# A change to a kernel

A Trainium2 kernel in Tile. Each change is traced through the code before it is run; then its result is given, and at the end why.

## The inputs

From the reference program:

~~~python
D_MODEL = 1024
BATCH = 1
SEQ = 1024
DEPTH = 1
N_META = 16
GRID_W = 64
HEAD_DIM = 64
BLOCK = 128
A_HEADS = 4
B_HEADS = 8
NA_ROWS_MAX = 8
NA_COLS = 16
C_HEADS = 8
C_KV_HEADS = 2
WINDOW = 128
T5_BUCKETS = 32
T5_MAX_DIST = 128
D_FF = 2816
N_BRANCH = 3
BRANCH_W = 512
A_COLS = 3 * A_HEADS * 2 * HEAD_DIM
B_COLS = 3 * B_HEADS * HEAD_DIM
C_COLS = (C_HEADS + 2 * C_KV_HEADS) * HEAD_DIM
IN_COLS = A_COLS + B_COLS + C_COLS
EPS = 1e-6
NEG = -1e30
kernel_name = "hybrid_gated_diff_natten_swa_encoder"
_drawn_inputs = setup_inputs
def setup_inputs(seed: int = 0) -> dict:
    key = jax.random.key(seed)
    ks = jax.random.split(key, 24)
    f32 = jnp.float32
    D = D_MODEL
    def nrm(k, shape, scale):
        return jax.random.normal(k, shape, f32) * scale
    def gain(k, shape):
        return 1.0 + 0.05 * jax.random.normal(k, shape, f32)
    return {
        "x": nrm(ks[0], (BATCH, SEQ, D), 1.0),
        "meta_tokens": nrm(ks[1], (N_META, D), 1.0),
        "t5_table": nrm(ks[2], (T5_BUCKETS, A_HEADS + C_HEADS), 0.5),
        "norm_ffn1": gain(ks[3], (DEPTH, D)),
        "w_ffn1_in": nrm(ks[4], (DEPTH, D, 2 * D_FF), D ** -0.5),
        "w_ffn1_out": nrm(ks[5], (DEPTH, D_FF, D), D_FF ** -0.5),
        "norm_mix": gain(ks[6], (DEPTH, D)),
        "w_in": nrm(ks[7], (DEPTH, D, IN_COLS), D ** -0.5),
        "lambda_q1": nrm(ks[8], (DEPTH, HEAD_DIM), 0.1),
        "lambda_k1": nrm(ks[9], (DEPTH, HEAD_DIM), 0.1),
        "lambda_q2": nrm(ks[10], (DEPTH, HEAD_DIM), 0.1),
        "lambda_k2": nrm(ks[11], (DEPTH, HEAD_DIM), 0.1),
        "subln_gain": gain(ks[12], (DEPTH, 2 * HEAD_DIM)),
        "natten_rpb": nrm(ks[13], (DEPTH, B_HEADS, 2 * NA_ROWS_MAX - 1, 2 * NA_COLS - 1), 0.5),
        "sink_logits": nrm(ks[14], (DEPTH, C_HEADS), 0.5),
        "w_branch": nrm(ks[15], (DEPTH, N_BRANCH, BRANCH_W, D), BRANCH_W ** -0.5),
        "w_gate": nrm(ks[16], (DEPTH, N_BRANCH, D, D), D ** -0.5),
        "w_out": nrm(ks[17], (DEPTH, D, D), D ** -0.5),
        "norm_ffn2": gain(ks[18], (DEPTH, D)),
        "w_ffn2_in": nrm(ks[19], (DEPTH, D, 2 * D_FF), D ** -0.5),
        "w_ffn2_out": nrm(ks[20], (DEPTH, D_FF, D), D_FF ** -0.5),
        "final_norm": gain(ks[21], (D,)),
    }
def setup_inputs(seed=0):
    import zlib
    import numpy as np
    out = dict(_drawn_inputs(seed))
    spreads = {}
    factors = {'lambda_k1': 8.0,
     'lambda_q2': 8.0,
     'subln_gain': 3.041,
     'sink_logits': 72.43,
     'norm_ffn2': 3.164}
    for name, (base, spread) in spreads.items():
        noise = np.random.default_rng([zlib.crc32(name.encode()), seed]).standard_normal(out[name].shape)
        drawn = base * np.exp(spread * noise) if base else spread * noise
        out[name] = __import__('jax').numpy.asarray(drawn.astype(out[name].dtype))
    for name, factor in factors.items():
        out[name] = (out[name] * factor).astype(out[name].dtype)
    return out
~~~

## The kernel

This version passes the check below. Parts that the changes do not touch are left out, as marked.

~~~python
import math
from contextlib import ExitStack
import concourse.bass as bass
import concourse.tile as tile
from concourse import mybir
from concourse.masks import make_identity
from concourse._compat import with_exitstack
F32 = mybir.dt.float32
F32R = mybir.dt.float32r
AF = mybir.ActivationFunctionType
ALU = mybir.AluOpType
P = 128
D = 1024
S = 1024
NM = 16
NT = S + NM
KT = D // P
DFF = 2816
NHT = DFF // P
EPS = 1e-6
BIG = 1e30
REL_A = 2064
REL_C = 512
REL_M = 160
NVEC = REL_A + REL_C + REL_M
WB = 128
W1 = NT // 4
W2 = S // 4
SLOT = (0, 1, 3, 4, 5, 6, 2)
class Trunk:
    def __init__(self, ctx, tc, a):
        self.ctx, self.tc, self.nc, self.a = ctx, tc, tc.nc, a
        self.rr = 0
    def setup(self):
        nc, tc, ctx, a = self.nc, self.tc, self.ctx, self.a
        self.cp = ctx.enter_context(tc.tile_pool(name="cp", bufs=1))
        self.pp = ctx.enter_context(tc.tile_pool(name="pp", bufs=1, space=bass.MemoryType.PSUM))
        self.dr = ctx.enter_context(tc.tile_pool(name="dr", bufs=1, space=bass.MemoryType.DRAM))
        cp = self.cp
        self.ident = cp.tile([P, P], F32, name="ident")
        make_identity(nc, self.ident)
        self.ones = cp.tile([P, P], F32, name="ones")
# ... lines 43 to 52 stand in the diff
        nc.vector.memset(self.zero16, 0.0)
        self.onec = cp.tile([P, NM], F32, name="onec")
        nc.vector.memset(self.onec, 1.0)
        self.R = cp.tile([P, NT], F32, name="R")
        self.gT = cp.tile([P, 25], F32, name="gT")
        self.g08 = cp.tile([P, 1], F32, name="g08")
        self.lamc = cp.tile([P, 2], F32, name="lamc")
        self.nsink = cp.tile([P, 8], F32, name="nsink")
        self.t15 = cp.tile([P, 8], F32, name="t15")
        self.h1d = self.dr.tile([KT, P, S], F32, name="h1d")
        self.h2t = self.dr.tile([8, P, D], F32, name="h2t")
        self.opd = self.dr.tile([3, 2, 7, P, 4 * W1], F32, name="opd")
        self.actd = self.dr.tile([NHT, P, S], F32, name="actd")
        self.optd = self.dr.tile([3, 2, 7, P, 1024], F32, name="optd")
        self.yd = self.dr.tile([12, P, S], F32, name="yd")
        self.gd = self.dr.tile([3 * KT, P, S], F32, name="gd")
        self.vecd = self.dr.tile([12, NVEC], F32, name="vecd")
        self.repA = self.dr.tile([P, 4 * REL_A], F32, name="repA")
        self.repC = self.dr.tile([P, 8 * (REL_C + REL_M)], F32, name="repC")
        self.rpbd = self.dr.tile([120, WB], F32, name="rpbd")
        self.repB = self.dr.tile([64, 120 * WB], F32, name="repB")
    BANKS = {"d": 1, "s": 3, "t": 3, "o": 1}
    DT = "stdstost"
    def ps(self, tag):
        return self.pp.tile([P, 512], F32, tag="ps_" + tag, name="ps_" + tag, bufs=self.BANKS[tag])
    def psd(self):
        tag = self.DT[self.rr % len(self.DT)]
        self.rr += 1
        return self.ps(tag)
    def copy_r(self, out, in_, scale=1.0):
        self.nc.scalar.activation(out, in_, AF.Copy, scale=scale)
# ... lines 84 to 88 left out
    def wcols(self, w, col, sub=None, raw=None):
        nc, wp = self.nc, self.wp
        if raw is None:
            raw = wp.tile([P, D], F32, tag="wr", name="wr", bufs=1)
# ... lines 93 to 96 left out
        H, L = (self.up.tile([P, 512], F32R, tag=tag, name=tag, bufs=4) for tag in ("wH", "wL"))
# ... lines 98 to 101 left out
    def dense(self, ps, W, XH, XL, c0, n, nk=KT):
        mm = self.nc.tensor.matmul
        order = self.KORD if nk == KT else range(nk)
        for i, k in enumerate(order):
# ... lines 106 to 109 left out
            mm(ps[:, :n], L[:, ks], XH[k][:, c0:c0 + n], start=False, stop=(i == nk - 1))
    pre = {}
    def ahead(self, W, col, chunks, tags):
        for (c0, n), tag in zip(chunks, tags):
            self.pre[col, c0] = ps = self.ps(tag)
            self.dense(ps, W, self.uh, self.ul, c0, n)
    def proj(self, box, col, c0, n):
        ps = self.pre.pop((col, c0), None)
        if ps is None:
            ps = self.dps()
            self.dense(ps, box["W"], self.uh, self.ul, c0, n)
        return ps
    def wfirst(self, col):
        W = self.W0.pop(col, None)
        return self.wcols(self.w_in, col, self.sub_pool) if W is None else W
    def new_u(self):
        self.uh = [self.up.tile([P, NT], F32R, tag=f"uh{k}", name=f"uh{k}") for k in range(KT)]
        self.ul = [self.up.tile([P, NT], F32R, tag=f"ul{k}", name=f"ul{k}") for k in range(KT)]
    def split_u(self, k, h, gcol, c0, n):
        g = self.gT[:, gcol + k:gcol + k + 1]
        self.nc.scalar.activation(self.uh[k][:, c0:c0 + n], h, AF.Copy, scale=g)
# ... lines 131 to 137 stand in the diff
            grp = [blocks[i]]
            while i + len(grp) < len(blocks) and len(grp) < 3 and blocks[i + len(grp)][2] == P and grp[0][2] == P:
                grp.append(blocks[i + len(grp)])
            n = grp[0][2]
            w = n * len(grp)
# ... lines 143 to 160 stand in the diff
        while i < len(blocks):
            b, n = blocks[i][0], blocks[i][2]
            k = 1
            while i + k < len(blocks) and blocks[i + k][2] == n:
                k += 1
            cs = slice(b, b + k)
# ... lines 167 to 175 stand in the diff
        for i, n in enumerate(("norm_ffn1", "norm_mix", "norm_ffn2")):
            nc.scalar.dma_start(out=cs[8 * i:8 * i + 8], in_=a[n][0].rearrange("(k p) -> k p", p=P))
        nc.scalar.dma_start(out=cs[24:25], in_=a["subln_gain"])
        pg = self.psd()
        nc.tensor.transpose(pg[:, :25], cs[:25, :], self.ident[:25, :25])
        nc.vector.tensor_copy(self.gT, pg[:, :25])
        nc.vector.tensor_scalar_mul(self.g08, pg[:, 24:25], 1.0 - 0.2)
    def load_x(self, pool, hT, blocks):
        nc, a = self.nc, self.a
        for b, c0, n in blocks:
            p1, th, tl = self.slot_tags(pool, 1, 6 if b == 8 else b % 7)
            xt = p1.tile([P, D], F32, tag=tl, name="xt")
            src = a["meta_tokens"] if b == 8 else a["x"][0, b * P:(b + 1) * P, :]
            nc.sync.dma_start(out=xt[:n], in_=src)
            for kq in range(2):
                ps = self.psd()
                for k in range(4):
                    nc.tensor.transpose(ps[:, k * n:(k + 1) * n], xt[:n, (4 * kq + k) * P:(4 * kq + k + 1) * P],
                                        self.ident[:n, :n])
                src = ps[:, :4 * n].rearrange("p (k c) -> p k c", c=n)
                dst = hT[:, 4 * kq:4 * kq + 4, c0:c0 + n]
# ... lines 197 to 200 left out
            sq = p1.tile([P, D], F32, tag=th, name="sq0")
            st = pool.tile([P, 2], F32, tag="st", name="st", bufs=4)
            nc.scalar.activation(sq[:n], xt[:n], AF.Square, accum_out=st[:n, 0:1])
            nc.vector.tensor_scalar(out=st[:n, 0:1], in0=st[:n, 0:1], scalar1=1.0 / D, scalar2=EPS,
                                    op0=ALU.mult, op1=ALU.add)
            nc.gpsimd.tensor_tensor(out=st[:n, 1:2], in0=st[:n, 0:1], in1=self.mhalf[:n, 0:1], op=ALU.pow)
            self.rstd_rows(st, [(1, c0, n)], pool)
    BW = 384
    def bias_steps(self, pool):
        nc, a = self.nc, self.a
        def lam():
            lt = pool.tile([P, 4, 64], F32, tag="lt", name="lt")
            for i, n in enumerate(("lambda_q1", "lambda_k1", "lambda_q2", "lambda_k2")):
                nc.gpsimd.dma_start(out=lt[:, i, :], in_=a[n].broadcast_to([P, 64]))
            ls = pool.tile([P, 2], F32, tag="st", name="ls", bufs=4)
            for i in range(2):
                nc.vector.tensor_tensor_reduce(out=lt[:, 2 * i, :], in0=lt[:, 2 * i, :], in1=lt[:, 2 * i + 1, :],
                                               scale=1.0, scalar=0.0, op0=ALU.mult, op1=ALU.add,
                                               accum_out=ls[:, i:i + 1])
            le = pool.tile([P, 2], F32, tag="st", name="le", bufs=4)
            nc.scalar.activation(le, ls, AF.Exp)
# ... lines 222 to 252 left out
        def rpb():
            rt = pool.tile([120, WB], F32, tag="lt", name="rt")
            nc.vector.memset(rt, 0.0)
            nc.gpsimd.dma_start(out=rt[:, 48:79], in_=a["natten_rpb"][0].rearrange("h r c -> (h r) c"))
            nc.vector.tensor_scalar_mul(rt, rt, -1.0)
            nc.gpsimd.dma_start(out=self.rpbd, in_=rt)
# ... lines 259 to 262 left out
    def skew(self, rep, rows, row_w, off, dims):
        src = rep[0:1, 0:1]
        return bass.AP(tensor=src.tensor, offset=src.offset + off, ap=[[row_w - 1, rows]] + [list(d) for d in dims])
    def slot_tags(self, pool, b, i):
        z = self.zmap(b, i)
        if z is None:
# ... lines 269 to 280 left out
    def build_b(self, pool, bt, w, blk, h, gcol, c0, tags):
# ... lines 282 to 289 left out
        for q, t in ((0, b11), (1, b12), (3, b22), (2, b21)):
            hs = slice((q % 2) * w, (q % 2) * w + w)
            rs = slice(c0 + hs.start, c0 + hs.stop)
            for kk in range(4):
                k = kk + 4 * (q // 2)
                nc.vector.scalar_tensor_tensor(
                    out=t[:, kk * w:(kk + 1) * w], in0=h[:, k, hs], scalar=self.gT[:, gcol + k:gcol + k + 1],
                    in1=self.R[:, rs], op0=ALU.mult, op1=ALU.mult)
# ... lines 298 to 301 left out
        t2, t3, t4 = b11, b12, b21
        tt(out=t1, in0=b12, in1=b11, op=ALU.subtract)
        tt(out=t2, in0=b22, in1=t1, op=ALU.subtract)
        tt(out=t3, in0=b22, in1=b12, op=ALU.subtract)
        tt(out=t4, in0=t2, in1=b21, op=ALU.subtract)
        for i, src in ((2, t2), (3, t3), (4, t1), (6, b22), (5, t4)):
# ... lines 308 to 320 left out
    def station(self, pool, srcs, nk=4):
        nc = self.nc
        n = nk * P
        ra = self.up.tile([P, D], F32, tag="wr", name="ra")
        rb = pool.tile([P, D], F32, tag="wr2", name="rb")
        a11, a12, a21, a22 = raw = [r[:, o:o + n] for r in (ra, rb) for o in (0, 512)]
        for t, src in zip(raw, srcs):
            nc.sync.dma_start(out=t.rearrange("p (k c) -> p k c", c=P), in_=src)
        s1 = pool.tile([P, 512], F32, tag="s1", name="s1")[:, :n]
        s2 = pool.tile([P, 512], F32, tag="s2", name="s2")[:, :n]
        tt = nc.gpsimd.tensor_tensor
        def mats(i):
            if i == 0:
                tt(out=s1, in0=a21, in1=a22, op=ALU.add)
                tt(out=s2, in0=s1, in1=a11, op=ALU.subtract)
                tt(out=a21, in0=a11, in1=a21, op=ALU.subtract)
            src = (a11, a12, s2, a21, s1, a22, s2)[i]
            W = self.wsplit(src)
            if i == 2:
                tt(out=s2, in0=a12, in1=s2, op=ALU.subtract)
            return W
        return mats
    def products(self, mats, bts, w, nk, evac, after=None):
        mm = self.nc.tensor.matmul
        for i in range(7):
            H, L = mats(i)
            for b, bt in bts:
# ... lines 348 to 350 left out
                ps = self.psd()[:, :w]
                for x, (ks, (bH, bL), cs) in enumerate(sl):
                    mm(ps, H[:, ks], bH[:, cs], start=(x == 0), stop=False)
                    mm(ps, H[:, ks], bL[:, cs], start=False, stop=False)
                for x, (ks, (bH, bL), cs) in enumerate(sl):
                    mm(ps, L[:, ks], bH[:, cs], start=False, stop=(x == nk - 1))
                evac(b, i, ps)
            if after is not None:
                after(i)
    def vadd(self, out, a, b, op=ALU.add):
        self.nc.vector.tensor_tensor(out=out, in0=a, in1=b, op=op)
    def ffn_in(self, pool, w_in, bt, w, second, emit, after):
        nc = self.nc
        units = [(0, (0,)), (1, (0,)), (0, (1,)), (1, (1,))] + [(j, (0, 1)) for j in range(2, NHT)]
        for x, (j, blks) in enumerate(units):
# ... lines 366 to 395 left out
    def ffn_out(self, bt, w, srcs, build, groups, scratch, cview, done):
        nks = (4, 4, 3)
        for c, nk in enumerate(nks):
# ... lines 399 to 435 left out
    def ffn1(self, hT):
# ... lines 437 to 439 left out
        with tc.tile_pool(name="f1", bufs=1, reuse_waits="tile") as pool:
# ... lines 441 to 443 left out
            self.load_x(pool, hT, [(8, 0, NM)] + [(b, NM + P * b, P) for b in range(4)])
            self.build_b(pool, bt, w, 0, hT[:, :, 0:2 * w], 0, 0, ("oA0", "oT0", "e0"))
            acts = {}
            nxt = [[None] * 7, [None] * 7]
            def second():
                self.load_x(pool, hT, [(b, NM + P * b, P) for b in range(4, 8)])
                self.build_b(pool, bt, w, 1, hT[:, :, 2 * w:4 * w], 0, 2 * w, ("oA1", "oT1", "e1"))
            side = self.bias_steps(pool)
            def emit(j, b, g, u):
# ... lines 453 to 458 left out
                nc.vector.scalar_tensor_tensor(out=o[:, q:q + 2, :].rearrange("p i w -> p (i w)"), in0=g, scalar=0.5,
                                               in1=u, op0=ALU.mult, op1=ALU.mult)
# ... lines 461 to 468 left out
                nc.sync.dma_start(out=dst[:, 3:7, :], in_=t)
            def build(c, b, i, nk):
                return self.load_b(pool, b, i, w, self.opd[c, b, SLOT[i], :, :nk * w], nk)
            def after(i):
                for b in range(2):
                    nxt[b][i] = build(0, b, i, 4)
            self.ffn_in(pool, a["w_ffn1_in"][0], bt, w, second, emit, after)
            def srcs(c, n, nk):
                rows = w1o[8 * c * P:(8 * c + 2 * nk) * P, :].rearrange("(k i p) d -> i p k d", i=2, p=P)
                return [rows[i, :, :, m * P:(m + 1) * P] for m in (n, n + 4) for i in range(2)]
            ssum = pool.tile([P, NT], F32, tag="oA1", name="ssum")
            def square(m):
                if m == 0:
                    nc.scalar.activation(ssum, hT[:, m, :], AF.Square)
                    return
                sq = pool.tile([P, NT], F32, tag=f"oT{m // 4}", name="sq")
                nc.scalar.activation(sq, hT[:, m, :], AF.Square)
                (nc.vector if m % 4 == 3 else nc.gpsimd).tensor_add(ssum, ssum, sq)
            def done(n, b, i):
                if i == 6 and b and n < 3:
                    for m in (n, n + 4):
# ... lines 490 to 495 stand in the diff
            wv, wk = [self.wcols(self.w_in, c) for c in (1024, 512)]
            self.W0 = {1024: wv, 512: wk}
# ... lines 498 to 514 stand in the diff
    QCH = [(NM, 512), (NM + 512, 512)]
    VCH = [(0, 272), (272, 256), (528, 256), (784, 256)]
    def q_steps(self, col, box):
        nc, mp = self.nc, self.mp
        def step(i, c0, n):
            def f():
                if i == 0:
                    box["W"] = self.wcols(self.w_in, col, self.sub_pool)
                    box["q"] = mp.tile([P, 2, S], F32R, tag="q", name="q", bufs=2)
                T = box["q"]
                ps = self.proj(box, col, c0, n)
                t = mp.tile([P, 512], F32, tag="t", name="t", bufs=2)
                nc.vector.scalar_tensor_tensor(out=t, in0=ps, scalar=-0.125, in1=self.R[:, c0:c0 + n],
                                               op0=ALU.mult, op1=ALU.mult)
                cs = slice(c0 - NM, c0 - NM + n)
                self.copy_r(T[0:64, 0, cs], t[0:64])
                self.copy_r(T[64:128, 1, cs], t[64:128])
                self.sub(T[64:128, 0, cs], t[0:64], T[0:64, 0, cs].bitcast(F32))
                self.sub(T[0:64, 1, cs], t[64:128], T[64:128, 1, cs].bitcast(F32))
            return f
        return [step(i, c0, n) for i, (c0, n) in enumerate(self.QCH)]
    def k_steps(self, col, box, kind):
        nc, mp = self.nc, self.mp
        width = 1136 if kind == "C" else NT
        def step(i, c0, n):
            def f():
# ... lines 541 to 550 left out
                nc.vector.tensor_mul(t[:, :n], ps[:, :n], self.R[:, c0:c0 + n])
                if kind == "A":
                    pieces = [(t[:, :n], lambda z: z[:, c0:c0 + n])]
                elif kind == "B":
                    if i == 0:
                        pieces = [(t[:, 0:16], lambda z: z[:, 512:528]), (t[:, 16:272], lambda z: z[:, 0:256])]
                    else:
                        d0 = c0 - NM if i == 1 else c0
                        pieces = [(t[:, :n], lambda z: z[:, d0:d0 + n])]
                else:
                    off = 16 if i == 0 else 0
                    pieces = []
                    for b in (2 * i, 2 * i + 1):
                        pieces.append((t[:, off:off + P], lambda z, b=b: z[:, 144 * b:144 * b + P]))
                        off += P
                    if i == 0:
                        pieces.append((t[:, None, 0:16].broadcast_to([P, 7, 16]),
# ... lines 568 to 582 left out
        return [step(i, c0, n) for i, (c0, n) in enumerate(self.VCH)]
    def v_steps(self, col, box, kind):
        nc, mp = self.nc, self.mp
# ... lines 586 to 600 left out
        def step(i, c0, n):
            def f():
                if i == 0:
                    box["W"] = self.wfirst(col)
                    box["v"] = mp.tile([P, 9, 2 * P], F32R, tag="v", name="v", bufs=2)
                    if kind == "B":
                        box["vs"] = mp.tile([P, 4, 2 * P], F32R, tag="vs", name="vs", bufs=2)
                        box["mv"] = mp.tile([P, NM], F32, tag="mv", name="mv", bufs=1)
# ... lines 609 to 612 left out
                if kind == "B" and i >= 2:
                    nc.vector.tensor_mul(t[:, :n], ps[:, :n], self.R[:, c0:c0 + n])
                    tv = t[:, 256:416].rearrange("p (b c) -> p b c", c=80)
                    nc.vector.tensor_copy(tv[:, :, 0:64], t[:, :256].rearrange("p (b c) -> p b c", c=P)[:, :, 0:64])
                    nc.vector.tensor_copy(tv[:, :, 64:80], box["mv"][:, None, :].broadcast_to([P, 2, NM]))
# ... lines 618 to 625 left out
                nc.vector.tensor_mul(t[:, :n], ps[:, :n], self.R[:, c0:c0 + n])
                if kind == "B" and i == 0:
                    nc.vector.tensor_copy(box["mv"], t[:, 0:NM])
# ... lines 629 to 632 left out
                if i == 0:
                    pm = self.ps("t")
                    nc.tensor.transpose(pm[:NM, 0:P], t[:, 0:NM], self.ident)
                    split(v, pm, slice(8, 9), slice(0, NM), 1)
            return f
        return [step(i, c0, n) for i, (c0, n) in enumerate(self.VCH)]
    def gate_steps(self, br, n, box):
        nc, mp = self.nc, self.mp
        def step(i, c0, w):
            def f():
# ... lines 643 to 647 left out
                nc.vector.tensor_mul(t, ps, self.R[:, c0:c0 + w])
                nc.sync.dma_start(out=self.gd[br * KT + n, :, c0 - NM:c0 - NM + w], in_=t)
            return f
        return [step(i, c0, w) for i, (c0, w) in enumerate(self.QCH)]
    def scores(self, ps, q, s, qs, kh, kl, ks, n, koff=0):
        mm = self.nc.tensor.matmul
        r = slice(64 * s, 64 * s + 64)
        mm(ps[:, :n], q[:, s, qs], kh[:, ks:ks + n], start=True, stop=False)
        mm(ps[:, :n], q[r, s, qs], kl[r, ks:ks + n], start=False, stop=True)
    def ttr(self, out, ps, bias, init, acc):
        self.nc.vector.tensor_tensor_reduce(out=out, in0=ps, in1=bias, scale=1.0, scalar=init, op0=ALU.add,
                                            op1=ALU.min, accum_out=acc)
    def cells(self, lst, rows, n):
        nc, mp = self.nc, self.mp
        pt = self.ps("t")
        for i, src in enumerate(lst):
            nc.tensor.transpose(pt[:rows, i * P:(i + 1) * P], src, self.ident)
        w = len(lst) * P
        pH = mp.tile([P, 512], F32R, tag="pH", name="pH", bufs=2)
        pL = mp.tile([P, 512], F32R, tag="pL", name="pL", bufs=2)
        self.copy_r(pH[:rows, :w], pt[:rows, :w])
        self.sub(pL[:rows, :w], pt[:rows, :w], pH[:rows, :w].bitcast(F32))
        return pH, pL
    pend = None
    def defer(self, f):
# ... lines 673 to 679 stand in the diff
        bq, bk, bv = {}, {}, {}
        proj = self.v_steps(1024 + h * P, bv, "A") + self.k_steps(512 + h * P, bk, "A") + self.q_steps(h * P, bq)
        steps = []
        st = {}
        def table(lo):
            def f():
                tb = mp.tile([P, 1600], F32, tag="tb", name="tb", bufs=2)
                nc.sync.dma_start(out=tb[:, :1424], in_=self.skew(
                    self.repA, P, 4 * REL_A, h * REL_A + 1040 + P * lo - 912, [[1, 1424]]))
                st["tb"], st["lo"] = tb, lo
            return f
        def smax(g, qi):
            def f():
                i = 2 * g + qi
                q, kh, kl = bq["q"], bk["kh"], bk["kl"]
                mx = mp.tile([P, 10], F32, tag="mx", name="mx", bufs=4)
                z = mx[:, 6:8]
                E = []
                for s in range(2):
                    e = mp.tile([P, NT], F32, tag="s", name="s", bufs=5)
                    for ci, (c0, n) in enumerate(((0, 348), (348, 348), (696, 344))):
# ... lines 701 to 703 left out
                        m = 3 * s + ci
                        self.ttr(e[:, c0:c0 + n], ps[:, :n], st["tb"][:, o:o + n],
                                 3e38 if ci == 0 else mx[:, m - 1:m], mx[:, m:m + 1])
                    nc.scalar.activation(e, e, AF.Exp, bias=mx[:, 3 * s + 2:3 * s + 3], scale=-1.0,
                                         accum_out=z[:, s:s + 1])
                    E.append(e)
# ... lines 710 to 713 left out
                nc.vector.scalar_tensor_tensor(out=E[0], in0=E[0], scalar=c[:, 0:1], in1=E[1],
                                               op0=ALU.mult, op1=ALU.add)
                st[qi] = E[0]
            return f
        def av(g, b):
            def f():
                v = bv["v"]
                if b == -1:
                    st["o"] = self.ps("o")
                    lst = [st[qi][:, 0:NM] for qi in range(2)]
                    rows = NM
                else:
                    lst = [st[qi][:, NM + (b + t) * P:NM + (b + t + 1) * P] for t in range(2) for qi in range(2)]
                    rows = P
                pH, pL = self.cells(lst, rows, len(lst))
                o = st["o"]
                def acc():
                    for t in range(len(lst) // 2):
                        kt = 8 if b == -1 else b + t
                        cs = slice(256 * t, 256 * t + 256)
                        first, last = b == -1, b == 6 and t == 1
                        mm = nc.tensor.matmul
                        mm(o[:, :256], v[:rows, kt, 0:P], pH[:rows, cs], start=first, stop=False)
                        mm(o[:, :256], v[:rows, kt, 0:P], pL[:rows, cs], start=False, stop=False)
                        mm(o[:, :256], v[:rows, kt, P:2 * P], pH[:rows, cs], start=False, stop=last)
                self.defer(acc)
            return f
        def norm(g):
            def f():
                self.defer(None)
                o = st["o"]
                sq = mp.tile([P, 256], F32, tag="sq", name="sq", bufs=2)
                nc.scalar.activation(sq, o[:, :256], AF.Square)
# ... lines 747 to 760 stand in the diff
            return f
        for g in range(4):
            if g % 2 == 0:
                steps.append(table(4 if g == 0 else 0))
            steps += [smax(g, 0), smax(g, 1)]
            steps += [av(g, b) for b in (-1, 0, 2, 4, 6)]
            steps.append(norm(g))
        return proj, steps
    def unit_b(self, t):
        nc, mp = self.nc, self.mp
        bq, bk, bv = {}, {}, {}
        proj = (self.v_steps(2560 + t * P, bv, "B") + self.k_steps(2048 + t * P, bk, "B")
                + self.q_steps(1536 + t * P, bq))
        steps = []
        st = {}
        def pos(b):
            return P * b + (NM if b >= 4 else 0)
        def table(s):
            def f():
                h = 2 * t + s
                tb = mp.tile([P, 1600], F32, tag="tb", name="tb", bufs=2)
                f3 = tb[:, :1024].rearrange("p (r y) -> p r y", y=64)
                base = h * 15 * WB + 63
                nc.sync.dma_start(out=f3[0:64, 0:15, :], in_=self.skew(
                    self.repB, 64, 120 * WB, base, [[WB, 15], [1, 64]]))
                nc.sync.dma_start(out=f3[64:128, 1:16, :], in_=self.skew(
                    self.repB, 64, 120 * WB, base, [[WB, 15], [1, 64]]))
                nc.gpsimd.memset(f3[0:64, 15:16, :], BIG)
                nc.gpsimd.memset(f3[64:128, 0:1, :], BIG)
                nc.gpsimd.tensor_tensor(out=f3, in0=f3, in1=self.cmask[:, None, :].broadcast_to([P, 16, 64]),
                                        op=ALU.add)
# ... lines 792 to 796 left out
        def smax(s, rp):
            def f():
                q, kh, kl = bq["q"], bk["kh"], bk["kl"]
                tb = st["tb"]
                if 2 <= rp <= 5:
                    sb = rp - 2
                    p0, nl = pos(sb), 512 - P * sb
                    segs = [(0, nl, 0, tb[:, 1024:1024 + nl]), (nl, NM, 576, self.zero16),
                            (nl + NM, 576 - nl, nl, tb[:, 1024 + nl:1600])]
                    width, cut = 592, (256, 384, 256, 336)[sb]
                elif rp < 2:
                    L = 7 - 2 * rp
                    p0, width, cut = 0, 528, 264
                    segs = [(0, 512, 0, tb[:, L * 64:L * 64 + 512]), (512, NM, 512, self.zero16)]
                else:
                    L = 15 - 2 * rp
                    p0, width, cut = 512, 528, 264
                    segs = [(0, NM, 512, self.zero16), (NM, 512, 0, tb[:, L * 64:L * 64 + 512])]
# ... lines 815 to 818 left out
                for b0, b1 in ((0, cut), (cut, width)):
                    ps = self.ps("s")
                    self.scores(ps, q, s, slice(rp * P, (rp + 1) * P), kh[:, s, :], kl, p0 + b0, b1 - b0)
                    for so, sn, dst, bias in segs:
                        lo, hi = max(so, b0), min(so + sn, b1)
                        if lo >= hi:
                            continue
                        self.ttr(e[:, dst + lo - so:dst + hi - so], ps[:, lo - b0:hi - b0],
                                 bias[:, lo - so:hi - so], 3e38 if np_ == 0 else mx[:, np_ - 1:np_],
                                 mx[:, np_:np_ + 1])
                        np_ += 1
                nc.scalar.activation(e[:, :width], e[:, :width], AF.Exp, bias=mx[:, np_ - 1:np_], scale=-1.0,
# ... lines 831 to 835 left out
        def av(s, g, part):
            def f():
# ... lines 838 to 848 left out
                if g in (0, 3):
# ... lines 850 to 858 left out
                    else:
                        pH, pL = self.cells([e[:, 512:528] for e in (e0, e1)], NM, 2)
                        acc(v[:NM, 8, vc], pH[:NM, :256], pL[:NM, :256], None, full, False, True)
# ... lines 862 to 880 left out
        def fin(s, g):
            def f():
                o = st["o"]
                r, x = slice(64 * s, 64 * s + 64), slice(64 - 64 * s, 128 - 64 * s)
                tmp = mp.tile([P, 256], F32, tag="sq", name="tmp", bufs=2)
# ... lines 886 to 890 left out
        for s in range(2):
            steps.append(table(s))
            for g in range(4):
                steps += [smax(s, 2 * g), smax(s, 2 * g + 1)]
                steps += [av(s, g, part) for part in range(3)]
                steps.append(fin(s, g))
        return proj, steps
    def unit_c(self, t, shared):
        nc, mp = self.nc, self.mp
# ... lines 900 to 909 left out
        def table():
            tb0 = mp.tile([P, 1600], F32, tag="tb", name="tb", bufs=2)
            tb = tb0[:, :1376].rearrange("p (h c) -> p h c", c=688)
            for i in range(2):
                h = 2 * t + i
                b = h * w
                for d0, n, off in ((0, P, b + 128), (144, P, b + 256), (288, P, b + 384),
                                   (416, P, b + 256), (544, NM, b + REL_C + 144), (560, P, b + 384)):
                    nc.sync.dma_start(out=tb[:, i, d0:d0 + n], in_=self.skew(self.repC, P, 8 * w, off, [[1, n]]))
                nc.gpsimd.tensor_scalar_mul(tb[:, i, P:P + NM], self.onec, self.t15[:, h:h + 1])
                nc.gpsimd.memset(tb[:, i, 272:288], BIG)
            st["tb"] = tb
        def smax(j):
            def f():
# ... lines 924 to 930 left out
                for i in range(2):
# ... lines 932 to 935 left out
                    nc.scalar.activation(e[:, i, :n], e[:, i, :n], AF.Exp, bias=mx[:, i:i + 1], scale=-1.0,
# ... lines 937 to 939 left out
                nc.scalar.activation(mx[:, 4:6], mx[:, 2:4], AF.Exp)
# ... lines 941 to 946 left out
        def av(j):
            def f():
# ... lines 949 to 952 left out
                blocks = [(b, 144 * (b - max(j - 1, 0))) for b in range(max(j - 1, 0), min(j + 1, 7) + 1)]
                groups = [blocks[0:2], blocks[2:3]] if len(blocks) == 3 else [blocks]
                first = True
                for grp in groups:
                    pH, pL = self.cells([e[:, i, c:c + P] for _, c in grp for i in range(2)], P, 0)
                    for x, (b, _) in enumerate(grp):
                        cs = slice(256 * x, 256 * x + 256)
                        mm(o[:, :256], v[:, b, vc], pH[:, cs], start=first, stop=False)
                        mm(o[:, :256], v[:, b, vc], pL[:, cs], start=False, stop=False)
                        first = False
                pH, pL = self.cells([e[:, i, P:P + NM] for i in range(2)], NM, 0)
                mm(o[:, :256], v[:NM, 8, vc], pH[:NM, :256], start=False, stop=False)
                mm(o[:, :256], v[:NM, 8, vc], pL[:NM, :256], start=False, stop=True)
                tmp = mp.tile([P, 256], F32, tag="sq", name="tmp", bufs=2)
                nc.scalar.copy(tmp[0:64], o[64:128, :256])
                if j % 2 == 0:
                    st["y"] = mp.tile([P, 256], F32, tag="y", name="y", bufs=2)
                y = st["y"]
                ys = slice(P * (j % 2), P * (j % 2) + P)
                nc.vector.tensor_add(y[0:64, ys], o[0:64, 0:128], tmp[0:64, 0:128])
                nc.vector.tensor_add(y[64:128, ys], o[0:64, 128:256], tmp[0:64, 128:256])
                if j % 2:
                    nc.sync.dma_start(out=self.yd[8 + t, :, P * (j - 1):P * (j + 1)], in_=y)
            return f
        steps.append(table)
        for j in range(8):
            steps += [smax(j), av(j)]
        return proj, steps
    def mixer(self):
        nc, a, tc = self.nc, self.a, self.tc
        with tc.tile_pool(name="mp", bufs=1, reuse_waits="tile") as mp:
# ... lines 984 to 990 stand in the diff
            self.dps = self.psd
            for f in units[0][0]:
                f()
            self.dps = lambda: self.ps("d")
            gates = [self.gate_steps(i // KT, i % KT, {}) for i in range(3 * KT)]
            gi = 0
            for i, (_, steps) in enumerate(units):
                fill = list(units[i + 1][0]) if i + 1 < len(units) else []
                for _ in range(self.GATES[i]):
                    fill += gates[gi]
                    gi += 1
                if i + 1 == len(units):
                    fill += [self.branch1_load] + self.branch0_steps()
                done = 0
                for k, f in enumerate(steps):
                    f()
                    want = (k + 1) * len(fill) // len(steps)
                    while done < want:
                        fill[done]()
                        done += 1
            self.W1 = self.wbranch(1, 0)
# ... lines 1012 to 1019 left out
        raw = self.wp.tile([P, 512], F32, tag="wr", name="wr", bufs=1)
# ... lines 1021 to 1023 left out
    def branch0_steps(self):
        up = self.up
        box = {}
        self.mg = []
        def step(n, ci):
            def f():
                if n == 0 and ci == 0:
# ... lines 1031 to 1034 left out
                if ci == 0:
                    box["W"] = self.wbranch(0, n)
                    if n < 7:
                        self.mg.append(up.tile([P, S], F32, tag=f"ul{n}", name=f"mg{n}"))
                    else:
                        self.mg.append(self.mp.tile([P, S], F32, tag="s", name=f"mg{n}", bufs=5))
                ps = self.ps("dt"[ci])
                self.dense(ps, box["W"], box["H"], box["L"], 512 * ci, 512, nk=4)
                self.nc.scalar.copy(self.mg[n][:, 512 * ci:512 * ci + 512], ps)
            return f
        return [step(n, ci) for n in range(KT) for ci in range(2)]
    def branch1_load(self):
        mp = self.mp
# ... lines 1048 to 1056 left out
        mp = self.mp
# ... lines 1058 to 1065 left out
    def merge(self):
        nc, tc, mp = self.nc, self.tc, self.mp
        mg = self.mg
        tc.keep_in_program_order(nc.scalar.preload_act_table_set("sigmoid_and_others"))
# ... lines 1070 to 1074 left out
        for br in (1, 2):
            yH, yL = self.y1 if br == 1 else self.branch2_load()
            for n in range(KT):
# ... lines 1078 to 1081 left out
                W = self.W1 if br == 1 and n == 0 else self.wbranch(br, n)
                for ci in range(2):
                    cs = slice(512 * ci, 512 * ci + 512)
                    pb = self.psd()
                    self.dense(pb, W, yH, yL, 512 * ci, 512, nk=4)
# ... lines 1087 to 1090 left out
        for n in range(KT):
            self.ul.append(self.up.tile([P, NT], F32R, tag=f"ul{(n + 7) % 8}", name=f"ul{n}"))
        cols = [(n, 0, S) for n in range(6)] + [(n, 512 * ci, 512) for ci in range(2) for n in range(6, KT)]
        for n, c0, w in cols:
# ... lines 1095 to 1097 left out
    def out_proj(self, pool, hp, hT):
        nc, a = self.nc, self.a
        mh, ml = self.uh, self.ul
        ssum = None
        for ci in range(2):
            cs = slice(512 * ci, 512 * ci + 512)
            prev, ssum = ssum, (hp if ci else pool).tile([P, 512], F32, tag="ssum" if ci else "bh06", name="ssum")
            for n in range(KT):
                W = self.wcols(a["w_out"][0], n * P, raw=pool.tile([P, D], F32, tag="wr2", name="rb") if n % 2 else None)
                res = pool.tile([P, 512], F32, tag=("oA1", "e1")[n % 2], name="res")
                nc.sync.dma_start(out=res, in_=self.h1d[n][:, cs])
                ps = self.psd()
                self.dense(ps, W, mh, ml, 512 * ci, 512)
                nc.vector.tensor_add(hT[:, n, cs], ps, res)
                if n == 0:
                    nc.scalar.activation(ssum, hT[:, n, cs], AF.Square)
                else:
                    sq = pool.tile([P, 512], F32, tag="oT1", name="sq")
                    nc.scalar.activation(sq, hT[:, n, cs], AF.Square)
                    nc.vector.tensor_add(ssum, ssum, sq)
                if ci and n == 0:
                    self.token_half(pool, hT, prev, 0)
# ... lines 1120 to 1126 stand in the diff
        pt = self.ps("t")
        for i in range(4):
            nc.tensor.transpose(pt[:, i * P:(i + 1) * P], hT[:, n, (4 * ci + i) * P:(4 * ci + i + 1) * P], self.ident)
        nc.scalar.copy(tt, pt.rearrange("p (i c) -> p i c", c=P))
        nc.scalar.dma_start(out=self.h2t[4 * ci:4 * ci + 4, :, n * P:(n + 1) * P].rearrange("i p c -> p i c"), in_=tt)
    def ffn2(self, hp):
        nc, a, tc = self.nc, self.a, self.tc
        w = W2
        w2o = a["w_ffn2_out"][0]
        with tc.tile_pool(name="f2", bufs=1, reuse_waits="tile") as pool:
            hT = hp.tile([P, KT, S], F32, tag="h", name="h2T")
            ssum = self.out_proj(pool, hp, hT)
            bt = [[None] * 7, [None] * 7]
            self.zmap = lambda b, i: i if b else 7 if i == 4 else None
            self.build_b(pool, bt, w, 0, hT[:, :, 0:512], 16, NM, ("oA0", "oT0", "e0"))
            nxt = [[None] * 7, [None] * 7]
            def second():
                self.token_half(pool, hT, ssum, 1)
                self.build_b(pool, bt, w, 1, hT[:, :, 512:1024], 16, NM + 512, ("oA1", "oT1", "e1"))
            acts, wos = {}, {}
            side = [(n, ci) for ci in range(2) for n in range(KT)]
            def emit(j, b, g, u):
# ... lines 1149 to 1151 left out
                nc.vector.scalar_tensor_tensor(out=o, in0=g, scalar=0.5, in1=u, op0=ALU.mult, op1=ALU.mult)
                nc.sync.dma_start(out=self.actd[j, :, 512 * b:512 * b + 512], in_=o)
                jj = 2 * (j // 2)
                if j % 2 == 0:
                    wos[b] = pool.tile([P, 4, w], F32, tag=("oT0", "oT1")[b], name="wo")
# ... lines 1157 to 1175 left out
            hacc = hp.tile([P, 8, D], F32, tag="h", name="hacc")
            for i in range(8):
                nc.sync.dma_start(out=hacc[:, i, :], in_=self.h2t[i])
            fn = pool.tile([P, D], F32, tag="oA0", name="fn")
            nc.gpsimd.dma_start(out=fn, in_=a["final_norm"].rearrange("(o d) -> o d", o=1).broadcast_to([P, D]))
            def srcs(c, n, nk):
                rows = self.actd[8 * c:8 * c + 2 * nk].rearrange("(k i) p t -> i p k t", i=2)
                return [rows[i, :, :, m * P:(m + 1) * P] for m in (n, n + 4) for i in range(2)]
            fst = {}
            def done(n, b, i):
# ... lines 1186 to 1189 left out
                first = i in (1, 4)
                if first:
                    fst[m] = pool.tile([P, 4], F32, tag="fst", name="fst", bufs=4)
                st = fst[m]
                sq = pool.tile([P, 512], F32, tag="oT1", name="fsq")
                nc.scalar.activation(sq, hacc[:, m, 512 * q:512 * q + 512], AF.Square, accum_out=st[:, q:q + 1])
                if first:
                    return
                nc.vector.tensor_add(st[:, 2:3], st[:, 0:1], st[:, 1:2])
                nc.vector.tensor_scalar(out=st[:, 2:3], in0=st[:, 2:3], scalar1=1.0 / D, scalar2=EPS,
                                        op0=ALU.mult, op1=ALU.add)
                nc.gpsimd.tensor_tensor(out=st[:, 3:4], in0=st[:, 2:3], in1=self.mhalf[:, 0:1], op=ALU.pow)
                for hh in range(2):
                    cs = slice(512 * hh, 512 * hh + 512)
                    h = hacc[:, m, cs]
                    nc.vector.scalar_tensor_tensor(out=h, in0=h, scalar=st[:, 3:4], in1=fn[:, cs],
                                                   op0=ALU.mult, op1=ALU.mult)
                    nc.sync.dma_start(out=a["out"][0, m * P:(m + 1) * P, cs], in_=h)
            self.pool = pool
            self.ffn_out(nxt, 512, srcs, build, lambda bt: [(0, bt)],
                         lambda b: [pool.tile([P, 512], F32, tag=t, name="ev") for t in ("e0", "e1", "oT0")],
                         lambda n, r, b, q: hacc[:, n + 4 * r, 512 * q:512 * q + 512], done)
    def run(self):
# ... lines 1213 to 1215 left out
        self.up = self.wp = self.ctx.enter_context(tc.tile_pool(name="up", bufs=1, reuse_waits="tile"))
        with tc.tile_pool(name="h1", bufs=1, side="right", reuse_waits="tile") as hp:
            self.ffn1(hp.tile([P, KT, NT], F32, tag="h", name="hT"))
        self.mixer()
        hp = self.ctx.enter_context(tc.tile_pool(name="h2", bufs=1, side="right", reuse_waits="tile"))
# ... lines 1221 to 1250 left out
def kernel(**inputs):
# ... lines 1252 to 1265 left out
    for i, (shape, dtype) in enumerate(_OUTS):
# ... lines 1267 to 1272 left out
~~~

## The check

Each version is built for the chip and then run in the instruction-level simulator with its race detector on. The run must end, and the outputs must be finite and agree with the reference within bounds. A version can fail by a data race, a semaphore race, a deadlock, NaN or inf, wrong values, a read of memory that it has not written, or a refusal by the build. The simulator fills memory that was never written with NaN and refuses most reads of bytes that still belong to an earlier tile. Tile gives a tile its slot at its first write; tiles of one tag take their slots in the order in which the code first writes them, while other ready work may be reordered; a deadlock over slots is found when the kernel is built.

## Change 1, to the kernel above

~~~diff
--- before.py
+++ after.py
@@ -43,10 +43,10 @@
         nc.vector.memset(self.ones, 1.0)
         self.o1024 = cp.tile([P, 2], F32, name="o1024")
         nc.vector.memset(self.o1024, 1.0 / D)
-        self.epsc = cp.tile([P, 1], F32, name="epsc")
-        nc.vector.memset(self.epsc, EPS)
-        self.epsp = cp.tile([P, 1], F32, name="epsp")
-        nc.vector.memset(self.epsp, EPS * P)
+        self.eps = cp.tile([P, 3], F32, name="eps")
+        for i, n in enumerate((1, P, D)):
+            nc.vector.memset(self.eps[:, i:i + 1], EPS * n)
+        self.epsc = {n: self.eps[:, i:i + 1] for i, n in enumerate((1, P, D))}
         self.mhalf = cp.tile([P, 16], F32, name="mhalf")
         nc.vector.memset(self.mhalf, -0.5)
         self.zero16 = cp.tile([P, NM], F32, name="zero16")
@@ -131,7 +131,7 @@
         self.nc.vector.scalar_tensor_tensor(
             out=self.ul[k][:, c0:c0 + n], in0=h, scalar=g, in1=self.uh[k][:, c0:c0 + n].bitcast(F32),
             op0=ALU.mult, op1=ALU.subtract)
-    def rstd_rows(self, r, blocks, pool, tag=None):
+    def rstd_rows(self, r, blocks, pool):
         nc = self.nc
         i = 0
         while i < len(blocks):
@@ -143,18 +143,17 @@
             dg = pool.tile([P, w], F32, tag="dg" if w <= P else "lt", name="dg", bufs=2 if w <= P else 1)
             for q, (b, c0, _) in enumerate(grp):
                 nc.vector.tensor_scalar_mul(dg[:n, q * n:(q + 1) * n], self.ident[:n, :n], r[:n, b:b + 1])
-            ps = self.ps(tag) if tag else self.psd()
+            ps = self.psd()
             nc.tensor.matmul(ps[:, :w], self.ones[:n, :], dg[:n, :w], start=True, stop=True)
             c0 = grp[0][1]
             nc.scalar.copy(self.R[:, c0:c0 + w], ps[:, :w])
             i += len(grp)
-    def stats_from_rows(self, rows, pool, blocks, base, tag=None, between=None):
+    def stats_from_rows(self, ssum, pool, blocks, base):
         nc = self.nc
-        ps = self.ps(tag) if tag else self.psd()
+        ps = self.psd()
         for b, c0, n in blocks:
-            for i, t in enumerate(rows):
-                nc.tensor.matmul(ps[:n, 2 * b:2 * b + 2], t[:, c0 - base:c0 - base + n], self.o1024,
-                                 start=(i == 0), stop=(i == len(rows) - 1))
+            nc.tensor.matmul(ps[:n, 2 * b:2 * b + 2], ssum[:, c0 - base:c0 - base + n], self.o1024,
+                             start=True, stop=True)
         v = pool.tile([P, 16], F32, tag="stv", name="stv")
         r = pool.tile([P, 16], F32, tag="str", name="str")
         i = 0
@@ -167,9 +166,15 @@
             nc.vector.tensor_scalar_add(v[:n, cs], ps[:n, 2 * b:2 * b + 2 * k:2], EPS)
             nc.gpsimd.tensor_tensor(out=r[:n, cs], in0=v[:n, cs], in1=self.mhalf[:n, 0:k], op=ALU.pow)
             i += k
-        if between is not None:
-            between()
-        self.rstd_rows(r, blocks, pool, tag)
+        self.rstd_rows(r, blocks, pool)
+    def rsqrt(self, r, t, ps, n):
+        nc = self.nc
+        nc.scalar.activation(r, ps, AF.Ln, bias=self.epsc[1], scale=1.0 / n)
+        nc.scalar.activation(r, r, AF.Exp, scale=-0.5)
+        nc.scalar.activation(t, r, AF.Square)
+        nc.vector.scalar_tensor_tensor(out=t, in0=ps, scalar=self.epsc[n], in1=t, op0=ALU.add, op1=ALU.mult)
+        nc.vector.tensor_scalar(out=t, in0=t, scalar1=-0.5 / n, scalar2=1.5, op0=ALU.mult, op1=ALU.add)
+        nc.vector.tensor_mul(r, r, t)
     def load_gains(self, pool):
         nc, a = self.nc, self.a
         cs = pool.tile([32, P], F32, tag="dg", name="cs", bufs=2)
@@ -490,6 +495,7 @@
                         nc.sync.dma_start(out=self.h1d[m], in_=hT[:, m, NM:NT])
                         square(m)
             self.pool = pool
+            tc.keep_in_program_order(nc.scalar.preload_act_table_set("natural_log_exp_and_others"))
             self.ffn_out(nxt, w, srcs, build, lambda bt: [(b, [bt[b]]) for b in range(2)],
                          lambda b: pool.tile([P, 3, w], F32, tag=f"e{b}", name="ev").rearrange("p q w -> q p w"),
                          lambda n, r, b, q: hT[:, n + 4 * r, (2 * b + q) * w:(2 * b + q + 1) * w], done)
@@ -498,17 +504,24 @@
             self.new_u()
             for k in self.KORD[:6]:
                 self.split_u(k, hT[:, k, :], 8, 0, NT)
-            last = []
-            for k, tag in ((3, "oT0"), (7, "oT1")):
+            chunks = [(0, 272), (272, 512), (784, 256)]
+            sums = [(self.ps("t"), c0, n) for c0, n in chunks]
+            def add_up(t, first, last):
+                for ps, c0, n in sums:
+                    nc.tensor.matmul(ps[:, :n], self.ones, t[:, c0:c0 + n], start=first, stop=last)
+            add_up(ssum, True, False)
+            for k, tag in ((7, "oT1"), (3, "oT0")):
                 for c0, n in ((0, 272), (272, NT - 272)):
                     self.split_u(k, hT[:, k, c0:c0 + n], 8, c0, n)
                     if c0 == 0:
                         sq = pool.tile([P, NT], F32, tag=tag, name="sq")
                         nc.scalar.activation(sq, hT[:, k, :], AF.Square)
-                        last.append(sq)
-            self.ahead(wv, 1024, self.VCH[:1], "sss")
-            self.stats_from_rows([ssum] + last, pool, [(b, NM + P * b, P) for b in range(8)] + [(8, 0, NM)], 0, "t",
-                                 lambda: self.ahead(wv, 1024, self.VCH[1:], "so" if 1 == 2 else "sso"))
+                if k == 3:
+                    self.ahead(wv, 1024, self.VCH[:1], "s")
+                add_up(sq, False, k == 3)
+            for (ps, c0, n), tag in zip(sums, ("s1", "s2", "s1")):
+                self.rsqrt(self.R[:, c0:c0 + n], pool.tile([P, 512], F32, tag=tag, name="rt")[:, :n], ps[:, :n], D)
+            self.ahead(wv, 1024, self.VCH[1:], "sso")
             self.ahead(wk, 512, self.VCH[:1], "d")
             for k in (3, 7):
                 nc.sync.dma_start(out=self.h1d[k], in_=hT[:, k, NM:NT])
@@ -673,7 +686,7 @@
         f, self.pend = self.pend, f
         if f:
             f()
-    GATES = [3, 3, 2, 2, 1, 1, 0, 1, 3, 3, 4, 1]
+    GATES = [2, 2, 2, 2, 1, 1, 0, 0, 4, 5, 4, 1]
     def unit_a(self, h):
         nc, mp = self.nc, self.mp
         box = {"q": None}
@@ -747,14 +760,7 @@
                 pm = self.ps("t")
                 nc.tensor.matmul(pm[:, :256], self.ones, sq, start=True, stop=True)
                 r = mp.tile([P, 256], F32, tag="y", name="rs", bufs=2)
-                nc.scalar.activation(r, pm[:, :256], AF.Ln, bias=self.epsc, scale=1.0 / P)
-                nc.scalar.activation(r, r, AF.Exp, scale=-0.5)
-                t2 = mp.tile([P, 256], F32, tag="sq", name="t2", bufs=2)
-                nc.scalar.activation(t2, r, AF.Square)
-                nc.vector.scalar_tensor_tensor(out=t2, in0=pm[:, :256], scalar=self.epsp, in1=t2,
-                                               op0=ALU.add, op1=ALU.mult)
-                nc.vector.tensor_scalar(out=t2, in0=t2, scalar1=-0.5 / P, scalar2=1.5, op0=ALU.mult, op1=ALU.add)
-                nc.vector.tensor_mul(r, r, t2)
+                self.rsqrt(r, mp.tile([P, 256], F32, tag="sq", name="t2", bufs=2), pm[:, :256], P)
                 nc.vector.scalar_tensor_tensor(out=r, in0=o[:, :256], scalar=self.g08, in1=r,
                                                op0=ALU.mult, op1=ALU.mult)
                 nc.sync.dma_start(out=self.yd[h, :, 256 * g:256 * g + 256], in_=r)
@@ -984,7 +990,6 @@
             self.mp = mp
             self.cmask = mp.tile([P, 64], F32, tag="cm", name="cmask")
             nc.sync.dma_start(out=self.cmask, in_=a["colmask"])
-            tc.keep_in_program_order(nc.scalar.preload_act_table_set("natural_log_exp_and_others"))
             shared = ({}, {})
             units = [self.unit_a(h) for h in range(4)] + [self.unit_b(t) for t in range(4)] + \
                     [self.unit_c(t, shared) for t in range(4)]
@@ -1120,7 +1125,7 @@
         return ssum
     def token_half(self, pool, hT, ssum, ci):
         nc = self.nc
-        self.stats_from_rows([ssum], pool, [(b, NM + 512 * ci + P * b, P) for b in range(4)], NM + 512 * ci)
+        self.stats_from_rows(ssum, pool, [(b, NM + 512 * ci + P * b, P) for b in range(4)], NM + 512 * ci)
     def token_major(self, pool, hT, n, ci, tag):
         nc = self.nc
         tt = pool.tile([P, 4, P], F32, tag=tag, name="tt")
~~~

### Trace

1. The diff, in order.
 - `setup`: `epsc` and `epsp` become one `[P, 3]` tile `self.eps`; `self.epsc` is now a dict of column views keyed 1, 128 and 1024.
 - `rstd_rows` and `stats_from_rows`: lose `tag`, `between` and the list of rows; PSUM comes from `self.psd()`.
 - `rsqrt`: new method; Ln, Exp and Square on ScalarE, then three VectorE instructions.
 - `ffn1`: an activation table preload before `ffn_out`; three "ps_t" tiles collect column sums; `self.R` is written by `rsqrt`; scratch tags "s1" and "s2"; k order 7, 3.
 - `GATES`: new numbers.
 - `norm`: calls `rsqrt`.
 - `mixer`: preload removed.
 - `token_half`: passes `ssum` instead of `[ssum]`.

2. Constants. `for i, n in enumerate((1, P, D))` writes columns 0, 1 and 2 with EPS, 128·EPS and 1024·EPS. The dict maps the same order: 1 to column 0, 128 to column 1, 1024 to column 2. Every column is memset before any reader. As bias and as scalar each view is a `[P, 1]` fp32 SBUF operand, which both engines take. The printed code has no other use of `epsc` or `epsp`; uses inside omitted lines cannot be ruled out, but those lines are stated to be untouched.

3. Signatures. `stats_from_rows(self, ssum, pool, blocks, base)` is called by `token_half` with `(ssum, pool, [...], NM + 512 * ci)`, which matches. `load_x` calls `self.rstd_rows(st, [(1, c0, n)], pool)`, which matches. The remaining call inside `stats_from_rows` passes `r, blocks, pool`. A single matmul per block with `start=True, stop=True` equals the old loop over a one-element list. For four blocks it writes columns 0 to 7 of one bank, each pair closed at once, so a later `first_mm` clearing bits costs nothing: no group there needs to add again.

4. Does `rsqrt` compute the same thing? With S the sum: Ln(S/n + EPS), then Exp(-0.5·) gives r near (S/n+EPS)^-0.5. Then t = r², t = (S + n·EPS)·t, t = -0.5/n·t + 1.5, r = r·t. This is one Newton step for (S/n + EPS)^-0.5. For n = 128 it repeats the removed lines of `norm` value for value. For n = 1024 it uses `epsc[1024]`. The result must be the rstd that the former route put into R; `o1024` held 1/D, so the mean plus EPS to the -0.5, the same quantity. Each VectorE instruction has one PSUM tensor at most (`in0=ps`), so the two-PSUM-input hazard is not met.

5. Does the sum contain each k exactly once? In `done`, n = 0, 1, 2 call `square` for 0, 4, 1, 5, 2, 6: m = 0 writes `ssum` and the other five add. The loop adds 7 and then 3. Eight in total. `self.ones` is `[P, P]` of 1.0, so every output partition receives the sum over the 128 input partitions, which is the broadcast that R needs. This also removes the diagonal-matrix step.

6. Column coverage: (0, 272), (272, 512), (784, 256) end at 272, 784 and 1040 = NT. The widest is 512 fp32 words, exactly a 2 KiB bank. R uses the hT column order, meta at 0 to 15 and tokens from 16, and `t[:, c0:c0 + n]` uses the same c0. Aligned.

7. Accumulation flags. Bank by bank: `add_up(ssum, True, False)` starts; k = 7 has `first=False, last=False`; k = 3 has `last` true. Between the starts and the finish, `ahead` opens a group with `start=True`, but in an "s" tile. The Trainium skill's page "PSUM — Partial Sum Buffer" says a `first_mm` clears only the bank holding its output, and live tiles do not share a bank. The three open sums therefore keep their bits.

8. Could the slots lock? "t" has three banks and `sums` holds all three. Until `rsqrt` has read them, no other "t" tile may be required. Work between: `split_u` (ScalarE and VectorE), Square, `ahead` with "s". None asks for "t". Afterwards `ahead` takes "s", "s", "o", then "d". Total: three "s", one "o", one "d", against banks 3, 1, 1. Exact fit, as before the change. The three sums wait at first write for `ffn_out`'s "t" tiles, whose evacuation does not wait on the sums.

9. The next printed "t" request is in `v_steps` at i = 0, `pm = self.ps("t")`, after its `t` was formed from `self.R`. That R needs `rsqrt` finished on the first sum, which frees that bank. The "s", "o" and "d" tiles are popped under (1024, 0), (1024, 272), (1024, 528), (1024, 784) and (512, 0). `VCH` holds those same c0 values, and the v steps with col 1024 and then the k steps with col 512 consume them ahead of any `psd()` that returns to those tags. No cycle.

10. Is uh[3] or uh[7] complete before `ahead` reads it? For k = 7 both column chunks are split, then for k = 3 both, and only then `if k == 3: self.ahead(...)`. All eight uh and ul tiles are in place for columns 0 to 271 and beyond. `sq` is created at c0 == 0 and Squares the whole `hT[:, k, :]`, 1040 columns, so `add_up` reads no unwritten column. Tags: "oT1" for 7 and "oT0" for 3; earlier holders are the `square` tiles for m = 6 and m = 2, released by their `tensor_add` into `ssum`.

11. Scratch. `pool.tile([P, 512], F32, tag="s1")[:, :n]` has the shape that `station` gives "s1" and "s2"; whether omitted `ffn_in` lines already use them in this pool is not printed, but `station(pool, ...)` is the only printed maker, and the growth would be 4 KiB at most. The third `rsqrt` reuses "s1": its Square waits for the first call's `tensor_mul(r, r, t)` on VectorE, which depends only on earlier work. Square writes all n columns before they are read.

12. R as destination: chunk 0 is overwritten by Ln after the older reads of R by `build_b`; Tile orders write after read. Exp runs in place on R, and the final `tensor_mul(r, r, t)` reads and writes identical elements, not a shifted overlap. Readers of R in `v_steps` come later in the program and depend on that multiply.

13. Activation tables. The preload is traced before `ffn_out`; the printed functions after it in ffn1 are Square, Copy, Ln and Exp. The page "ScalarE: Activation LUTs" says natural_log_exp_and_others holds both exp and ln, that cheap functions fill every set, and that a back-end pass puts a load before any activation needing one. The mixer's printed functions are the same kinds, so its removed preload leaves no function without its table. The removed line carried no wait.

14. `GATES`: old sum 3+3+2+2+1+1+0+1+3+3+4+1 = 24; new sum 2+2+2+2+1+1+0+0+4+5+4+1 = 24 = 3·KT. `gi` ends at 24, never past the list. Unit 0 now appends gates 0 and 1, unit 9 gates 14 to 18, unit 11 gate 23 ahead of `branch1_load`. So every `gd` row is still written, and every read of uh/ul by a gate precedes `branch0_steps` taking "ul" slots. In each unit `want` reaches `len(fill)` at the last step, so next-unit projections remain complete. Gates sit behind projections in the fill and use the rotating "d" bank and weight slots, with nothing held across units.

15. `norm`: the inline "sq" tile is first written by Square inside `rsqrt`, where `t2` was first written before. Same order of slots; `sq` is already read by the matmul.

16. Forecast: no fault is found. The riskiest new access is the three sums holding all "t" banks while projection groups open around them; the `rsqrt` loop placed before `self.ahead(wv, 1024, self.VCH[1:], "sso")` and before any other "t" request closes it. Residual doubt lies in the omitted lines.

Verdict before the run: it passes the check (chance of passing: 88 in 100).

### Result

The version passed the check.

## Why change 1 passed

A near version deadlocked:

~~~text
DeadlockException: Deadlock detected!
Tile epsp_76 (needed by I-77, InstMemset from kernel.py::51) is waiting for a slot of tag 'epsp' (without tag= or offset=, a tile's tag is its name) of pool 'cp' (bufs=1); all of that tag's slots are held by epsp_74.
Tile rt_9334 (needed by I-9337, InstActivation from kernel.py::176) is waiting for a slot of tag 's1' of pool 'f1' (bufs=1); all of that tag's slots are held by rt_9320.
Tile ps_s_9492 (needed by I-9493, InstMatmult from kernel.py::110) is waiting for a slot of tag 'ps_s' (without tag= or offset=, a tile's tag is its name) of pool 'pp' (bufs=3); all of that tag's slots are held by ps_s_9292, ps_s_9341, ps_s_9366.
[cut]
~~~

From that version to this one (the hunks that bear on the fault; 4 others are left out):

~~~diff
--- before.py
+++ after.py
@@ -44,10 +44,8 @@
         self.o1024 = cp.tile([P, 2], F32, name="o1024")
         nc.vector.memset(self.o1024, 1.0 / D)
-        self.epsc = cp.tile([P, 1], F32, name="epsc")
-        nc.vector.memset(self.epsc, EPS)
-        self.epsp = {}
-        for n in (P, D):
-            self.epsp[n] = cp.tile([P, 1], F32, name="epsp")
-            nc.vector.memset(self.epsp[n], EPS * n)
+        self.eps = cp.tile([P, 3], F32, name="eps")
+        for i, n in enumerate((1, P, D)):
+            nc.vector.memset(self.eps[:, i:i + 1], EPS * n)
+        self.epsc = {n: self.eps[:, i:i + 1] for i, n in enumerate((1, P, D))}
         self.mhalf = cp.tile([P, 16], F32, name="mhalf")
         nc.vector.memset(self.mhalf, -0.5)
@@ -172,8 +170,8 @@
     def rsqrt(self, r, t, ps, n):
         nc = self.nc
-        nc.scalar.activation(r, ps, AF.Ln, bias=self.epsc, scale=1.0 / n)
+        nc.scalar.activation(r, ps, AF.Ln, bias=self.epsc[1], scale=1.0 / n)
         nc.scalar.activation(r, r, AF.Exp, scale=-0.5)
         nc.scalar.activation(t, r, AF.Square)
-        nc.vector.scalar_tensor_tensor(out=t, in0=ps, scalar=self.epsp[n], in1=t, op0=ALU.add, op1=ALU.mult)
+        nc.vector.scalar_tensor_tensor(out=t, in0=ps, scalar=self.epsc[n], in1=t, op0=ALU.add, op1=ALU.mult)
         nc.vector.tensor_scalar(out=t, in0=t, scalar1=-0.5 / n, scalar2=1.5, op0=ALU.mult, op1=ALU.add)
         nc.vector.tensor_mul(r, r, t)
~~~

The pass could most easily have broken in `setup`, where each of three constants must live until the last `rsqrt` that reads it. In this version they share one tile, `self.eps = cp.tile([P, 3], F32, name="eps")`. Each value is a column view of it, so one slot of pool `cp` (`bufs=1`) serves all three. Both kinds of reader, `bias=self.epsc[1]` and `scalar=self.epsc[n]`, take a view of bytes that the memsets have already written.

The near version made `self.epsp[n] = cp.tile([P, 1], F32, name="epsp")` twice, for P and for D. The rule comes from the message: without `tag=` or `offset=`, a tile's tag is its name. Both tiles therefore had tag 'epsp', with a single slot. Its first entry names the pair: epsp_76, for I-77 (InstMemset), waits while epsp_74 holds the slot. The P tile cannot be released before `norm` has read it, far later, and that work needs R, whose `rsqrt` with n = D needs the second tile.

The entries for `rt_9334` and `ps_s_9492` are likely consequences. The first `rsqrt` cannot finish without the D constant, so "s1" stays held, R is missing and the three "s" tiles are not consumed.

On a chip. No chip run of this version is shown, and a pass in the simulator leaves that open.

The trace in hindsight. The forecast was right. Step 2 comes nearest: it establishes one tile with three columns, memset before any reader. It checks values and operand legality, though, and does not say that separate tiles of one name in `cp` would contend for one slot. Steps 8, 9 and 11 follow slots with care, but for "t", "s" and "s1", and step 16 places the main risk at the "t" banks. The near run's root entry is elsewhere.

The pass settles for this build the doubts in steps 2 and 11 about left-out uses of `epsc` or `epsp` and about room for "s1" and "s2". Steps 8 and 13 partly rested on left-out lines of `ffn_out`.

To carry over. When a change creates several long-lived constants in a loop from a `bufs=1` pool, check that each tile has its own name or tag, that the tag has enough `bufs`, or that all are views of one tile. With `bufs=1`, two live tiles of one tag wait for one slot.
